# Rework of the latent-attention (MLA) rotary layout, query up-projection accumulation and score scheduling by head pairs

A Trainium2 kernel in Tile, reviewed for correctness before it was run.

## The reference

~~~python
import math
import jax
import jax.numpy as jnp
from jax import lax
import numpy as np
D_MODEL = 2048
BATCH = 1
SEQ = 256
DEPTH = 2
DIFF_HEADS = 8
DIFF_HEAD_DIM = 64
DIFF_WIDTH = DIFF_HEADS * 2 * DIFF_HEAD_DIM
PARTIAL_ROPE_DIM = DIFF_HEAD_DIM // 4
MLA_HEADS = 8
MLA_Q_RANK = 512
MLA_KV_RANK = 256
MLA_NOPE_DIM = 128
MLA_ROPE_DIM = 64
MLA_V_DIM = 128
MLA_WIDTH = MLA_HEADS * MLA_V_DIM
IN_SIZES = (DIFF_WIDTH, DIFF_WIDTH, DIFF_WIDTH, MLA_Q_RANK, MLA_KV_RANK, MLA_ROPE_DIM, D_MODEL, D_MODEL)
IN_COLS = 3 * DIFF_WIDTH + MLA_Q_RANK + MLA_KV_RANK + MLA_ROPE_DIM + 2 * D_MODEL
D_FF = -((-8 * D_MODEL) // (3 * 256)) * 256
PLE_DIM = 256
ROPE_THETA = 500000.0
Q_BLOCK = 128
NORM_EPS = 1e-6
SUBLN_EPS = 1e-5
kernel_name = 'hybrid_diffattn_mla_gated_encoder'
def rmsnorm(x, g, eps=NORM_EPS):
    xf = x.astype(jnp.float32)
    y = xf * lax.rsqrt(jnp.mean(xf * xf, axis=-1, keepdims=True) + eps)
    return (y * g.astype(jnp.float32)).astype(x.dtype)
def rope_tables(positions, dim):
    inv_freq = ROPE_THETA ** (-jnp.arange(0, dim, 2, dtype=jnp.float32) / dim)
    ang = positions.astype(jnp.float32)[..., None] * inv_freq
    return jnp.cos(ang), jnp.sin(ang)
def apply_rope(x, cos, sin):
    x1, x2 = jnp.split(x.astype(jnp.float32), 2, axis=-1)
    c = cos[:, :, None, :]
    s = sin[:, :, None, :]
    return jnp.concatenate([x1 * c - x2 * s, x2 * c + x1 * s], axis=-1).astype(x.dtype)
def apply_partial_rope(x, cos, sin):
    return jnp.concatenate([apply_rope(x[..., :PARTIAL_ROPE_DIM], cos, sin), x[..., PARTIAL_ROPE_DIM:]], axis=-1)
def to_blocks(t):
    b, s = t.shape[:2]
    return jnp.swapaxes(t.reshape((b, s // Q_BLOCK, Q_BLOCK) + t.shape[2:]), 0, 1)
def from_blocks(t):
    t = jnp.swapaxes(t, 0, 1)
    return t.reshape((t.shape[0], t.shape[1] * t.shape[2]) + t.shape[3:])
def diff_attention(q, k, v, lam):
    b, s = q.shape[:2]
    qh = q.reshape(b, s, DIFF_HEADS, 2, DIFF_HEAD_DIM)
    kh = k.reshape(b, s, DIFF_HEADS, 2, DIFF_HEAD_DIM)
    scale = DIFF_HEAD_DIM ** -0.5
    def one_block(qb):
        scores = jnp.einsum('bqhcd,bkhcd->bhcqk', qb, kh).astype(jnp.float32) * scale
        probs = jax.nn.softmax(scores, axis=-1)
        weights = probs[:, :, 0] - lam * probs[:, :, 1]
        return jnp.einsum('bhqk,bkhe->bqhe', weights.astype(v.dtype), v)
    return from_blocks(lax.map(one_block, to_blocks(qh)))
def latent_attention(q_nope, q_rope, k_nope, k_rope, v):
    scale = (MLA_NOPE_DIM + MLA_ROPE_DIM) ** -0.5
    def one_block(qs):
        qn, qr = qs
        scores = (jnp.einsum('bqhd,bkhd->bhqk', qn, k_nope).astype(jnp.float32)
                  + jnp.einsum('bqhr,bkr->bhqk', qr, k_rope).astype(jnp.float32)) * scale
        probs = jax.nn.softmax(scores, axis=-1)
        return jnp.einsum('bhqk,bkhd->bqhd', probs.astype(v.dtype), v)
    return from_blocks(lax.map(one_block, (to_blocks(q_nope), to_blocks(q_rope))))
def setup_inputs(seed: int = 0) -> dict:
    key = jax.random.key(seed)
    ks = iter(jax.random.split(key, 32))
    f32 = jnp.float32
    def w(shape, fan_in):
        return jax.random.normal(next(ks), shape, f32) * (fan_in ** -0.5)
    def gain(shape):
        return 1.0 + 0.02 * jax.random.normal(next(ks), shape, f32)
    x = jax.random.normal(next(ks), (BATCH, SEQ, D_MODEL), f32)
    p = jax.random.normal(next(ks), (DEPTH, BATCH, SEQ, PLE_DIM), f32)
    offsets = jax.random.randint(next(ks), (BATCH, 1), 0, SEQ, dtype=jnp.int32)
    positions = jnp.arange(SEQ, dtype=jnp.int32)[None, :] + offsets
    return {
        'x': x,
        'p': p,
        'positions': positions,
        'g_mix': gain((DEPTH, D_MODEL)),
        'w_in': w((DEPTH, D_MODEL, IN_COLS), D_MODEL),
        'lambda_q1': 0.1 * jax.random.normal(next(ks), (DEPTH, DIFF_HEAD_DIM), f32),
        'lambda_k1': 0.1 * jax.random.normal(next(ks), (DEPTH, DIFF_HEAD_DIM), f32),
        'lambda_q2': 0.1 * jax.random.normal(next(ks), (DEPTH, DIFF_HEAD_DIM), f32),
        'lambda_k2': 0.1 * jax.random.normal(next(ks), (DEPTH, DIFF_HEAD_DIM), f32),
        'g_subln': gain((DEPTH, 2 * DIFF_HEAD_DIM)),
        'g_q_latent': gain((DEPTH, MLA_Q_RANK)),
        'w_q_up': w((DEPTH, MLA_Q_RANK, MLA_HEADS * (MLA_NOPE_DIM + MLA_ROPE_DIM)), MLA_Q_RANK),
        'g_kv_latent': gain((DEPTH, MLA_KV_RANK)),
        'w_kv_up': w((DEPTH, MLA_KV_RANK, MLA_HEADS * (MLA_NOPE_DIM + MLA_V_DIM)), MLA_KV_RANK),
        'w_branch_diff': w((DEPTH, DIFF_WIDTH, D_MODEL), DIFF_WIDTH),
        'w_branch_mla': w((DEPTH, MLA_WIDTH, D_MODEL), MLA_WIDTH),
        'w_out': w((DEPTH, D_MODEL, D_MODEL), D_MODEL),
        'g_ffn': gain((DEPTH, D_MODEL)),
        'w_gate_up': w((DEPTH, D_MODEL, 2 * D_FF), D_MODEL),
        'w_down': w((DEPTH, D_FF, D_MODEL), D_FF),
        'w_ple_in': w((DEPTH, PLE_DIM, D_MODEL), PLE_DIM),
        'g_ple': gain((DEPTH, D_MODEL)),
        'w_ple_gate': w((DEPTH, D_MODEL, D_MODEL), D_MODEL),
        'g_final': gain((D_MODEL,)),
    }
def reference(x, p, positions, g_mix, w_in, lambda_q1, lambda_k1, lambda_q2, lambda_k2, g_subln,
              g_q_latent, w_q_up, g_kv_latent, w_kv_up, w_branch_diff, w_branch_mla, w_out,
              g_ffn, w_gate_up, w_down, w_ple_in, g_ple, w_ple_gate, g_final):
    f32 = jnp.float32
    b, s, _ = x.shape
    cos_p, sin_p = rope_tables(positions, PARTIAL_ROPE_DIM)
    cos_m, sin_m = rope_tables(positions, MLA_ROPE_DIM)
    split_at = [int(c) for c in np.cumsum(IN_SIZES)[:-1]]
    for i in range(DEPTH):
        lam_init = 0.8 - 0.6 * math.exp(-0.3 * i)
        h = rmsnorm(x, g_mix[i])
        z = h @ w_in[i]
        dq, dk, dv, cq, ckv, kr, ga, gb = jnp.split(z, split_at, axis=-1)
        dq = apply_partial_rope(dq.reshape(b, s, 2 * DIFF_HEADS, DIFF_HEAD_DIM), cos_p, sin_p)
        dk = apply_partial_rope(dk.reshape(b, s, 2 * DIFF_HEADS, DIFF_HEAD_DIM), cos_p, sin_p)
        dv = dv.reshape(b, s, DIFF_HEADS, 2 * DIFF_HEAD_DIM)
        lam = (jnp.exp(jnp.sum(lambda_q1[i].astype(f32) * lambda_k1[i].astype(f32)))
               - jnp.exp(jnp.sum(lambda_q2[i].astype(f32) * lambda_k2[i].astype(f32))) + lam_init)
        od = diff_attention(dq, dk, dv, lam)
        od = rmsnorm(od, g_subln[i], SUBLN_EPS) * (1.0 - lam_init)
        y_diff = od.reshape(b, s, DIFF_WIDTH) @ w_branch_diff[i]
        qf = (rmsnorm(cq, g_q_latent[i]) @ w_q_up[i]).reshape(b, s, MLA_HEADS, MLA_NOPE_DIM + MLA_ROPE_DIM)
        q_nope = qf[..., :MLA_NOPE_DIM]
        q_rope = apply_rope(qf[..., MLA_NOPE_DIM:], cos_m, sin_m)
        kvf = (rmsnorm(ckv, g_kv_latent[i]) @ w_kv_up[i]).reshape(b, s, MLA_HEADS, MLA_NOPE_DIM + MLA_V_DIM)
        k_nope = kvf[..., :MLA_NOPE_DIM]
        v_mla = kvf[..., MLA_NOPE_DIM:]
        k_rope = apply_rope(kr[:, :, None, :], cos_m, sin_m)[:, :, 0, :]
        om = latent_attention(q_nope, q_rope, k_nope, k_rope, v_mla)
        y_mla = om.reshape(b, s, MLA_WIDTH) @ w_branch_mla[i]
        merged = jax.nn.sigmoid(ga) * y_diff + jax.nn.sigmoid(gb) * y_mla
        x = x + merged @ w_out[i]
        gu = rmsnorm(x, g_ffn[i]) @ w_gate_up[i]
        gate, up = jnp.split(gu, 2, axis=-1)
        x = x + (jax.nn.silu(gate) * up) @ w_down[i]
        e = p[i] @ w_ple_in[i]
        x = x + jax.nn.sigmoid(rmsnorm(x, g_ple[i]) @ w_ple_gate[i]) * e
    return rmsnorm(x, g_final)
_drawn_inputs = setup_inputs
def setup_inputs(seed=0):
    import zlib
    import numpy as np
    out = dict(_drawn_inputs(seed))
    spreads = {}
    factors = {'g_mix': 3.196,
     'g_subln': 5.048,
     'g_q_latent': 8.0,
     'g_kv_latent': 8.0,
     'g_ffn': 3.364,
     'g_ple': 153.422,
     'g_final': 23.891}
    for name, (base, spread) in spreads.items():
        noise = np.random.default_rng([zlib.crc32(name.encode()), seed]).standard_normal(out[name].shape)
        drawn = base * np.exp(spread * noise) if base else spread * noise
        out[name] = jnp.asarray(drawn.astype(out[name].dtype))
    for name, factor in factors.items():
        out[name] = (out[name] * factor).astype(out[name].dtype)
    return out
~~~

## The kernel before

This version passed the check below.

~~~python
import itertools
import math
from contextlib import ExitStack
import numpy as np
import concourse.bass as bass
import concourse.tile as tile
from concourse import mybir
from concourse._compat import with_exitstack
from concourse.masks import make_identity
F32 = mybir.dt.float32
F32R = mybir.dt.float32r
I32 = mybir.dt.int32
AF = mybir.ActivationFunctionType
ALU = mybir.AluOpType
AX = mybir.AxisListType
P = 128
T = 256
DM = 2048
NC = DM // P
DEPTH = 2
DH = 8
MH = 8
QR = 512
KVR = 256
DFF = 5632
NF = DFF // P
PLE = 256
THETA = 500000.0
EPS = 1e-6
SUB_EPS = 1e-5
MLA_SCALE = (128 + 64) ** -0.5
FF_PARTS = ((0, 14), (14, 28), (28, 44))
PT = 8
W_BUFS = 4
WARM = 8
BOTH = 6
PAD = 96 - 64 - 8
STEP = 48
NO_SYNC = mybir.DependencyInfo(mybir.DependencyClass.NoSync, mybir.DependencyReason.DATA)
TWO_PI = 2.0 * math.pi
C1 = 6.28125
C2 = float(np.float32(math.floor((TWO_PI - C1) * 2.0**20) / 2.0**20))
C3 = float(np.float32(TWO_PI - C1 - C2))
ROUND = 12582912.0
PI_IN = float(np.nextafter(np.float32(math.pi), np.float32(0)))
@with_exitstack
def encoder(ctx, tc, x, p, positions, cols, lams, wq, wk, wv, wcq, wckv, wkr, wga, wgb,
            w_q_up, w_kn, w_v, w_bd, w_bm, w_out, w_gate, w_up, w_down, w_pin, w_pg, rope_c, out):
    nc = tc.nc
    V, A, PE = nc.vector, nc.scalar, nc.tensor
    PSUM = bass.MemoryType.PSUM
    pool = lambda name, bufs=1, **k: ctx.enter_context(tc.tile_pool(name=name, bufs=bufs, **k))
    const = pool("const")
    wts = pool("wts")
    tmp = pool("tmp")
    stat = pool("stat")
    ps_mm = pool("ps_mm", 4, space=PSUM)
    ps_s = pool("ps_s", 2, space=PSUM)
    ps_at = pool("ps_at", 2, space=PSUM)
    def scratch(tag, bufs, n=T):
        return tmp.tile([P, n], F32, tag=tag, name=tag, bufs=bufs)
    def bank(ps=ps_at, tag="at", name="at", shape=(P, 2 * T)):
        return ps.tile(list(shape), F32, tag=tag, name=name)
    def tt(o, a, b, op):
        return V.tensor_tensor(out=o, in0=a, in1=b, op=op)
    def stt(o, a, s, b, op0, op1):
        return V.scalar_tensor_tensor(out=o, in0=a, scalar=s, in1=b, op0=op0, op1=op1)
    def ts(o, a, s1, s2, op0, op1=ALU.bypass):
        return V.tensor_scalar(out=o, in0=a, scalar1=s1, scalar2=s2, op0=op0, op1=op1)
    ua = [const.tile([P, 2 * T], F32R, name=f"ua{j}") for j in range(NC)]
    ub = [const.tile([P, 2 * T], F32R, name=f"ub{j}") for j in range(NC)]
    def slot(name):
        return lambda j, dt=F32: const.tile([P, 2, T], dt, tag=f"{name}{j}", name=f"{name}{j}")
    fa, fb, fc = slot("fa"), slot("fb"), slot("fc")
    def operand(t):
        return t.rearrange("p c t -> p (c t)")
    xT = const.tile([P, NC, T], F32, name="xT")
    gcol = const.tile([P, cols.shape[1] + PAD], F32, name="gcol")[:, : cols.shape[1]]
    rc = const.tile([P, rope_c.shape[1]], F32, name="rc")
    nc.scalar.dma_start(gcol, cols)
    off = {}
    at = 0
    for name, n in COLS:
        off[name] = at
        at += n
    def g(name, i=0):
        return gcol[:, off[name] + i : off[name] + i + 1]
    ident = const.tile([P, P], F32, name="ident")
    make_identity(nc, ident)
    ones_r = const.tile([P, P], F32R, name="ones")
    ones = ones_r.bitcast(F32)
    V.memset(ones, 1.0)
    times = const.tile([P, 6], F32, name="times")
    for k in range(6):
        nc.gpsimd.memset(times[:, k : k + 1], 64.0 * 0.25 ** (k % 3) * (EPS if k > 2 else 1.0 / DM))
    swap, swaps, halves = (rc[:, 4 + j * P : 4 + (j + 1) * P] for j in range(3))
    aside = [fa(j) for j in range(5)]
    posi = aside[0][:, 0, :].bitcast(I32)
    posf = aside[0][:, 1, :]
    def tables():
        V.tensor_copy(posf, posi)
        got = []
        for i, name in enumerate("pm"):
            ang, k, r, a = (aside[j + i][:, m, :] for j in (1, 3) for m in range(2))
            ts(ang, posf, rc[:, 2 * i : 2 * i + 1], None, ALU.mult)
            ts(k, ang, 1.0 / TWO_PI, ROUND, ALU.mult, ALU.add)
            ts(k, k, ROUND, None, ALU.subtract)
            stt(r, k, -C1, ang, ALU.mult, ALU.add)
            stt(r, k, -C2, r, ALU.mult, ALU.add)
            stt(r, k, -C3, r, ALU.mult, ALU.add)
            ts(r, r, PI_IN, -PI_IN, ALU.min, ALU.max)
            stt(a, r, -1.0, r, ALU.mult, ALU.min)
            ts(a, a, math.pi / 2, None, ALU.add)
            cs = const.tile([P, T], F32, name="cos_" + name)
            sn = const.tile([P, T], F32, name="sin_" + name)
            A.activation(cs, a, AF.Sin)
            A.activation(sn, r, AF.Sin)
            ts(sn, sn, rc[:, 2 * i + 1 : 2 * i + 2], None, ALU.mult)
            got += [cs, sn]
        return got
    neg_lam = const.tile([P, DEPTH], F32, name="neg_lam")
    gsub = const.tile([P, DEPTH], F32, name="gsub")
    lam_s = const.tile([P, DEPTH, 2], F32, name="lam_s")
    lam_in = tmp.tile([P, 2, T], F32, tag="E", name="lam_in", bufs=2).rearrange("p l (f d) -> p l f d", f=4)
    def small_loads():
        for o, i in (
            (rc, rope_c),
            (posi, positions.to_broadcast([P, T])),
            (lam_in, lams.to_broadcast([P, DEPTH * 256]).rearrange("p (l f d) -> p l f d", l=DEPTH, f=4)),
        ):
            tc.keep_in_program_order(nc.sync.dma_start(o, i))
    def lambdas():
        prs = fb(2)
        for i in range(DEPTH):
            lam_init = 0.8 - 0.6 * math.exp(-0.3 * i)
            pr = prs[:, i, :128].rearrange("p (f d) -> p f d", f=2)
            tt(pr, lam_in[:, i, 0:2, :], lam_in[:, i, 2:4, :], ALU.mult)
            V.tensor_reduce(out=lam_s[:, i, :], in_=pr, axis=AX.X, op=ALU.add)
            A.activation(lam_s[:, i, :], lam_s[:, i, :], AF.Exp)
            tt(neg_lam[:, i : i + 1], lam_s[:, i, 1:2], lam_s[:, i, 0:1], ALU.subtract)
            ts(neg_lam[:, i : i + 1], neg_lam[:, i : i + 1], -lam_init, None, ALU.add)
            ts(gsub[:, i : i + 1], g("g_subln", i), 1.0 - lam_init, None, ALU.mult)
    def piece(src, n, high=0, low=0):
        w = wts.tile([P, PT * P], F32, tag="w32", name="w32", bufs=W_BUFS)
        lo = wts.tile([P, PT * P + 64], F32R, tag="wlo", name="wlo", bufs=3)[:, low : low + PT * P]
        if not step:
            step.append(wts.tile([P, STEP], F32, tag="step", name="step", bufs=1))
            nc.gpsimd.memset(step[0], 0.0)
        hi = wts.tile([P, PT * P + 64], F32R, tag="whi", name="whi", bufs=3)[:, high : high + PT * P]
        m = n * P
        dst = w[:, :m]
        if len(src.shape) == 3:
            dst = dst.rearrange("p (a b) -> p a b", a=src.shape[1])
        nc.sync.dma_start(dst, src)
        last_split[:] = A.activation(hi[:, :m], w[:, :m], AF.Copy), tt(lo[:, :m], w[:, :m], hi[:, :m].bitcast(F32), ALU.subtract)
        if chores:
            with after_splits():
                chores.pop(0)()
        return hi, lo
    def squared(c):
        for j in range(c // 2, c // 2 + 2):
            sq0.append(fb(j))
            A.activation(sq0[j], xT[:, 2 * j : 2 * j + 2, :], AF.Square)
            if j:
                tt(sq0[0], sq0[0], sq0[j], ALU.add)
    last_split, last_mm, chores, sq0, step = [], [], [], [], []
    def after_splits():
        stack = ExitStack()
        for i in last_split:
            stack.enter_context(tc.issue_after(i.ins))
        return stack
    def emit(acc, hi, lo, at, us, first, last, inside=None):
        for j, u in enumerate(us):
            s, start, stop = slice((at + j) * P, (at + j + 1) * P), first and j == 0, last and j == len(us) - 1
            lead = PE.matmul(acc, hi[:, s], u, start=start, stop=False)
            if inside and inside[0] == j:
                with tc.issue_after(lead.ins):
                    inside[1]()
            rest = PE.matmul(acc[:, T:], lo[:, s], u[:, :T], start=False, stop=stop)
            if inside and inside[0] == j:
                tc.keep_in_program_order(rest)
    def product(src, us, inside=None):
        acc = bank(ps_mm, "mm", "mm")
        n = len(us)
        for a in range(0, n, PT):
            m = min(PT, n - a)
            hi, lo = piece(src[:, a * P : (a + m) * P], m)
            emit(acc, hi, lo, 0, us[a : a + m], a == 0, a + m == n, inside and (inside[0] - a, inside[1]))
        return acc
    def pair(src, us):
        n = len(us)
        hi, lo = piece(src.rearrange("n p m -> p n m"), 2 * n)
        for j in range(2):
            acc = bank(ps_mm, "mm", "mm")
            emit(acc, hi, lo, j * n, us, True, True)
            yield acc
    def joined(acc, o=None):
        t = scratch("join", 3)
        A.activation(t, acc[:, T:], AF.Copy)
        o = scratch("a", 4) if o is None else o
        tt(o, acc[:, :T], t, ALU.add)
        return o
    def split(u, src, gain=None):
        hi, lo = u[:, :T], u[:, T:]
        if gain is None:
            return A.activation(hi, src, AF.Copy), tt(lo, src, hi.bitcast(F32), ALU.subtract)
        return A.activation(hi, src, AF.Copy, scale=gain), stt(lo, src, gain, hi.bitcast(F32), ALU.mult, ALU.subtract)
    def rsqrt(src, n, eps, width):
        v, y, a = (stat.tile([P, 2 * DH], F32, tag="r" + s, name="r" + s, bufs=2)[:, :width] for s in "vya")
        ts(v, src, 1.0 / n, eps, ALU.mult, ALU.add)
        ts(y.bitcast(I32), v.bitcast(I32), -0.5, 1597463007.0, ALU.mult, ALU.add)
        for _ in range(3):
            stt(a, y, -0.5, y, ALU.mult, ALU.mult)
            tt(a, a, v, ALU.mult)
            stt(y, a, 1.5, y, ALU.add, ALU.mult)
        return y
    def rsqrt_column(src, y, tag):
        c = stat.tile([P, 3], F32, tag="c" + tag, name="c" + tag, bufs=1)
        h = stat.tile([P, 1], F32, tag="h" + tag, name="h" + tag, bufs=1)
        yield stt(c, times[:, :3], src, times[:, 3:], ALU.mult, ALU.add)
        yield ts(y.bitcast(I32), c[:, 0:1].bitcast(I32), -0.5, 1597463007.0 - 2.0**31, ALU.mult, ALU.add)
        for k in range(3):
            yield stt(h, y, c[:, k : k + 1], y, ALU.mult, ALU.mult)
            yield stt(y, h, -3.0, y, ALU.add, ALU.mult)
    def square_into(acc, src, first):
        if first:
            A.activation(acc, src, AF.Square)
        else:
            sq = scratch("sq", 2)
            A.activation(sq, src, AF.Square)
            tt(acc, acc, sq, ALU.add)
    def in_parts(sums):
        u = stat.tile([P, 2 * T], F32R, tag="sums", name="sums", bufs=1)
        split(u, sums)
        return u
    def row_norm(u):
        s = bank()
        for j in range(2):
            PE.matmul(s[:, :T], ones_r, u[:, j * T : (j + 1) * T], start=j == 0, stop=j == 1)
        v, a = (scratch("sh", 2) for _ in range(2))
        y = stat.tile([P, T], F32, tag="row", name="row", bufs=2)
        ts(v, s[:, :T], 1.0 / DM, EPS, ALU.mult, ALU.add)
        ts(y.bitcast(I32), v.bitcast(I32), -0.5, 1597463007.0, ALU.mult, ALU.add)
        for _ in range(3):
            stt(a, y, -0.5, y, ALU.mult, ALU.mult)
            tt(a, a, v, ALU.mult)
            stt(y, a, 1.5, y, ALU.add, ALU.mult)
        return y
    def column(row):
        t = scratch("sh", 2)
        c = stat.tile([P, 2], F32, tag="rcol", name="rcol", bufs=1)
        for b in range(2):
            tt(t[:, b * P : (b + 1) * P], row[:, b * P : (b + 1) * P], ident, ALU.mult)
        V.tensor_reduce(out=c, in_=t.rearrange("p (b t) -> p b t", b=2), axis=AX.X, op=ALU.add)
        return c
    def norm(sums, n):
        s = bank()
        for j, a in enumerate(sums):
            for b in range(2):
                PE.matmul(s[:, b : b + 1], a[:, b * P : (b + 1) * P], ones[:, 0:1], start=j + b == 0, stop=j + b == len(sums))
        return rsqrt(s[:, 0:2], n, EPS, 2)
    def spread(col, copied=True):
        s = bank()
        for b in range(2):
            PE.matmul(s[:, b * P : (b + 1) * P], col[:, b : b + 1].to_broadcast([P, P]), ident, start=b == 0, stop=b == 1)
        if not copied:
            return s[:, :T]
        row = stat.tile([P, T], F32, tag="row", name="row", bufs=2)
        A.activation(row, s[:, :T], AF.Copy)
        return row
    def normed(sums, *products):
        rows, parts = [], in_parts(sums)
        inside = (13, lambda: rows.append(row_norm(parts))), None, None
        got = [joined(product(w, us, inside=i)) for (w, us), i in zip(products, inside)]
        return rows[0], got
    def squares():
        return stat.tile([P, T], F32, tag="ssq", name="ssq", bufs=2)
    def stream(us, gain):
        acc = squares()
        def add(c):
            split(us[c], xT[:, c, :], g(gain, c))
            square_into(acc, xT[:, c, :], c == 0)
        return acc, add
    def accumulate(n, acc):
        tt(xT[:, n, :], xT[:, n, :], acc[:, :T], ALU.add)
        tt(xT[:, n, :], xT[:, n, :], acc[:, T:], ALU.add)
    krs = [const.tile([P, 2 * T], F32R, name=f"kr{j}") for j in range(2)]
    for t in krs:
        nc.gpsimd.memset(t.bitcast(F32), 0.0)
    def rotated(a, c_, s_, o=None):
        r = bank()
        if o is None:
            PE.matmul(r[:, T:], halves, a, start=True, stop=True)
        PE.matmul(r[:, :T], swap if o is not None else swaps, a, start=True, stop=True)
        t = scratch("sh", 2)
        tt(t, r[:, :T], s_, ALU.mult)
        tt(a, a if o is not None else r[:, T:], c_, ALU.mult)
        tt(a, a, t, ALU.add)
        if o is None:
            for j, t in enumerate(krs):
                split(t[64 * j : 64 * j + 64], a[64 * j : 64 * j + 64])
        else:
            split(o, a)
    def narrow(src, us):
        acc = bank(ps_mm, "mm", "mm")
        w = wts.tile([P, PT * P], F32, tag="w32", name="w32", bufs=W_BUFS)
        nc.sync.dma_start(w, src)
        w = w.rearrange("p (c m) -> p c m", m=64)
        for a in range(0, NC, PT):
            both = wts.tile([P, PT * P + 64], F32R, tag="whi", name="whi", bufs=3)[:, : PT * P]
            hi, lo = (both.rearrange("p (c f m) -> p c f m", f=2, m=64)[:, :, f, :] for f in range(2))
            part = w[:, a : a + PT, :]
            A.activation(hi, part, AF.Copy)
            tt(lo, part, hi.bitcast(F32), ALU.subtract)
            for j in range(PT):
                PE.matmul(acc, both[:, j * P : (j + 1) * P], us[a + j], start=a + j == 0, stop=a + j == NC - 1)
        return acc
    def three(q, k):
        return [(q[:, :T], k[:, T:]), (q[:, T:], k[:, :T]), (q[:, :T], k[:, :T])]
    def scores(*maps):
        Ss = [bank(ps_s, "S", "S", (P, 2, T)) for _ in maps]
        for b in range(2):
            for j in range(len(maps[0])):
                for S, pairs in reversed(list(zip(Ss, maps))):
                    q, k = pairs[j]
                    PE.matmul(S[:, b, :], q[:, b * P : (b + 1) * P], k, start=j == 0, stop=j == len(pairs) - 1)
        return Ss
    def exps(S, E, scale):
        nm, sm, rs = (stat.tile([P, 2], F32, tag=t, name=t, bufs=4) for t in ("nm", "sm", "rsum"))
        V.tensor_reduce(out=nm, in_=S, axis=AX.X, op=ALU.max, negate=True)
        ts(nm, nm, scale, None, ALU.mult)
        for b in range(2):
            last_exp[0] = A.activation(E[:, b, :], S[:, b, :], AF.Exp, bias=nm[:, b : b + 1], scale=scale, accum_out=sm[:, b : b + 1])
        V.reciprocal(out=rs, in_=sm)
        return rs
    def turned(W, parts=False):
        tp = bank(shape=(P, 2, T))
        for kb in range(2):
            for b in range(2):
                PE.transpose(tp[:, kb, b * P : (b + 1) * P], W[:, b, kb * P : (kb + 1) * P], ident)
        wt = [tmp.tile([P, 2, T], F32R if parts else F32, tag="wt", name="wt", bufs=4) for _ in range(1 + parts)]
        A.activation(wt[0], tp, AF.Copy)
        if not parts:
            return wt[0]
        tt(wt[1], tp, wt[0].bitcast(F32), ALU.subtract)
        return wt
    def head(vals, kb, h):
        return vals[:, kb, h // 4, (h % 4) * P : (h % 4 + 1) * P]
    def weights(tag="E", dt=F32):
        return tmp.tile([P, 2, T], dt, tag=tag, name=tag, bufs=2)
    last_exp = [None]
    ROPE16 = [(j + 8) if j < 8 else (j - 8) if j < 16 else j for j in range(32)]
    def values(src, us, load=None):
        vals = stat.tile([P, 2, 2, 512], F32, tag="vals", name="vals", bufs=1)
        n = len(us)
        order = [(half, a, 2) for half in range(2) for a in range(0, n, 2)]
        if load:
            order = [(half, a, 1) for a in range(BOTH) for half in range(2)] + [s for s in order if s[1] >= BOTH]
        banks = {}
        for half, a, m in order:
            if a == 0:
                banks[half] = [bank(ps_mm, "mm", "mmv") for _ in range(2)]
            if load and not half:
                load(a, m)
            hi, lo = piece(src[half][:, a * 512 : (a + m) * 512], 4 * m, 32, 16)
            for j in range(m):
                s = slice(j * 512, (j + 1) * 512)
                for b in range(2):
                    xh = us[a + j][:, b * P : (b + 1) * P]
                    xl = us[a + j][:, T + b * P : T + (b + 1) * P]
                    PE.matmul(banks[half][b], xh, hi[:, s], start=a + j == 0, stop=False)
                    PE.matmul(banks[half][b], xl, hi[:, s], start=False, stop=False)
                    last_mm[:] = [PE.matmul(banks[half][b], xh, lo[:, s], start=False, stop=a + j == n - 1)]
            if half or a + m < n:
                yield
            if a + m == n:
                for b in range(2):
                    A.activation(vals[:, b, half, :], banks[half][b], AF.Copy)
                if not half:
                    yield vals
    A.activation(lam_s[:, 0, :], ones[:, 0:2], AF.Copy)
    warm = bank()
    for _ in range(WARM):
        PE.matmul(warm[:, :P], ones, ones, start=True, stop=True)
    def load(c, m):
        tc.keep_in_program_order(nc.sync.dma_start(xT[:, c : c + m, :], x[:, c : c + m, :]))
        if c + m == NC:
            small_loads()
        for j in range(c, c + m):
            split(ua[j], xT[:, j, :], g("g_mix0", j))
    for L in range(DEPTH):
        steps = values(wv[L], ua, None if L else load)
        for vd in steps:
            if L == 0 and vd is not None:
                chores.extend(lambda c=c: squared(c) for c in range(0, NC, 4))
                for _ in range(4):
                    next(steps)
                with after_splits():
                    tt(sq0[0][:, 0, :], sq0[0][:, 0, :], sq0[0][:, 1, :], ALU.add)
                    parts_ = in_parts(sq0[0][:, 0, :])
                    R = row_norm(parts_)
                    next(steps)
                    rcol = column(R)
                    cos_p, sin_p, cos_m, sin_m = tables()
                    lambdas()
                break
            if L:
                parts_ = in_parts(acc)
                next(steps)
                R = row_norm(parts_)
                next(steps)
                rcol = column(R)
                break
        for v in steps:
            vd = vd if v is None else v
        for b in range(2):
            ts(vd[:, b], vd[:, b], rcol[:, b : b + 1], None, ALU.mult)
        cr, sr, crm, srm = (t[:, j, :] for t in (fc(0), fc(1)) for j in range(2))
        for o, t in ((cr, cos_p), (sr, sin_p), (crm, cos_m), (srm, sin_m)):
            tt(o, t, R, ALU.mult)
        qk = [(ub[h], operand(fa(h, F32R))) for h in range(DH)]
        def queries_keys(h, *inside):
            for which, w in enumerate((wq, wk)):
                a = joined(product(w[L, h], ua, inside=(8, inside[which]) if inside else None))
                sh = scratch("sh", 2)
                V.stream_shuffle(sh, a, ROPE16)
                tt(sh, sh, sr, ALU.mult)
                tt(a, a, cr, ALU.mult)
                tt(a, a, sh, ALU.add)
                split(qk[h][which], a)
        cq, ckv = ub[8:12], ub[12:14]
        qn, kn, qr = [], [], ub[14:]
        def latent(us, w, raws):
            ss = squares()
            for c in range(len(us)):
                tt(raws[c], joined(product(w[L, c], ua)), R, ALU.mult)
                square_into(ss, raws[c], c == 0)
            return ss
        def latent_norm(us, gain, raws, col):
            rl = spread(col)
            for c in range(len(us)):
                stt(raws[c], raws[c], g(f"{gain}{L}", c), rl, ALU.mult, ALU.mult)
                split(us[c], raws[c])
        def keys_up(n):
            for acc in pair(w_kn[L, n : n + 2], ckv):
                kn.append(operand(fb(len(kn), F32R)))
                split(kn[-1], joined(acc))
        def queries_up(n):
            for acc in pair(w_q_up[L, n : n + 2], cq):
                if n < MH:
                    qn.append(operand(fa(len(qn), F32R)))
                    split(qn[-1], joined(acc))
                else:
                    if n > MH:
                        qr.append(operand(fc(len(qr) - 2, F32R)))
                    at = qr[len(qr) - 1] if n > MH else qr[ropes[0]]
                    rotated(joined(acc), cos_m, sin_m, at)
                    ropes[0] += 1
        ropes = [0]
        raws = [t[:, m, :] for t in (fb(5), fb(6), fb(7)) for m in range(2)]
        rq, rkv = raws[:4], raws[4:]
        skv = latent(ckv, wckv, rkv)
        sq = latent(cq, wcq, rq)
        lcols = []
        queries_keys(0, lambda: lcols.append(norm([skv], KVR)), lambda: lcols.append(norm([sq], QR)))
        queries_keys(1, lambda: latent_norm(ckv, "g_kv_latent", rkv, lcols[0]), lambda: latent_norm(cq, "g_q_latent", rq, lcols[1]))
        def beside():
            for h in range(2, DH):
                if h < 6:
                    keys_up(2 * h - 4)
                elif h == 7:
                    rotated(joined(narrow(wkr[L], ua)), crm, srm)
                yield
                queries_keys(h)
                yield
            settle(0)
            for n in (8, 0, 2, 10):
                queries_up(n)
                yield
            settle(4)
            for n in (4, 6):
                queries_up(n)
        def gate(w, store, n):
            tt(store(n), joined(product(w[L, n], ua)), R, ALU.mult)
        def gate_a(n):
            if n % 2 == 0:
                gas.append(fa(n // 2))
            return gas[n // 2][:, n % 2, :]
        def gate_b(n):
            if n % 2 == 0:
                gbs.append(fb(n // 2))
            return gbs[n // 2][:, n % 2, :]
        gas, gbs = [], []
        def sigmoid(sg):
            si = A.activation(sg, sg, AF.Sigmoid)
            tc.add_manual_dep(si.ins, last_exp[0].ins.name, NO_SYNC, reason="one change of tables")
        fill = beside()
        od, ods = [], ub[:8]
        ssd = stat.tile([P, 2 * DH], F32, tag="ssd", name="ssd", bufs=1)
        def diff_weights(h):
            q, k = qk[h]
            E = [weights(), weights("E1")]
            halves = [slice(c * 64, (c + 1) * 64) for c in range(2)]
            r = [exps(S, e, 0.125) for S, e in zip(scores(*(three(q[d], k[d]) for d in halves)), E)]
            ts(r[1], r[1], neg_lam[:, L : L + 1], None, ALU.mult)
            for b in range(2):
                A.activation(E[0][:, b, :], E[0][:, b, :], AF.Copy, scale=r[0][:, b : b + 1])
                stt(E[0][:, b, :], E[1][:, b, :], r[1][:, b : b + 1], E[0][:, b, :], ALU.mult, ALU.add)
            return E[0]
        def diff_out(h, W):
            wt = turned(W)
            yield
            o = bank()
            for b in range(2):
                for kb in range(2):
                    PE.matmul(o[:, b * P : (b + 1) * P], wt[:, kb, b * P : (b + 1) * P], head(vd, kb, h), start=kb == 0, stop=kb == 1)
            f = fa(h)
            od.append(f[:, 0, :])
            A.activation(od[h], o[:, :T], AF.Copy)
            for b in range(2):
                A.activation(f[:, 1, :P], od[h][:, b * P : (b + 1) * P], AF.Square, accum_out=ssd[:, 2 * h + b : 2 * h + b + 1])
        def settle(h0):
            rd = rsqrt(ssd[:, 2 * h0 : 2 * h0 + 8], P, SUB_EPS, 8)
            for h in range(h0, h0 + 4):
                t = bank()
                for b in range(2):
                    o, j = od[h][:, b * P : (b + 1) * P], 2 * (h - h0) + b
                    ts(o, o, rd[:, j : j + 1], None, ALU.mult)
                    PE.transpose(t[:, b * P : (b + 1) * P], o, ident)
                split(ods[h], t[:, :T], gsub[:, L : L + 1])
        def pipelined(weigh, put, heads, step):
            W = weigh(0)
            for h in range(heads):
                step()
                nxt = weigh(h + 1) if h + 1 < heads else None
                out = put(h, W)
                next(out)
                step()
                next(out, None)
                W = nxt
        pipelined(diff_weights, diff_out, DH, lambda: next(fill, None))
        for _ in fill:
            pass
        vm, = (v for v in values(w_v[L], ckv) if v is not None)
        oms = ub[8:]
        todo = iter(range(NC))
        def mla_weights(h):
            E = weights()
            S, = scores(three(qn[h], kn[h]) + three(qr[h // 2], krs[h % 2]))
            r = exps(S, E, MLA_SCALE)
            for b in range(2):
                ts(E[:, b, :], E[:, b, :], r[:, b : b + 1], None, ALU.mult)
            return E
        def mla_out(h, W):
            v = head(vm, slice(None), h)
            vs = weights("E1", F32R)
            vh, vl = vs[:, :, :P], vs[:, :, P:]
            A.activation(vh, v, AF.Copy)
            tt(vl, v, vh.bitcast(F32), ALU.subtract)
            wh, wl = turned(W, True)
            yield
            o = bank()
            for kb in range(2):
                for j, (a, b) in enumerate(((vh, wh), (vh, wl), (vl, wh))):
                    PE.matmul(o[:, :T], a[:, kb, :], b[:, kb, :], start=kb + j == 0, stop=kb + j == 3)
            split(oms[h], o[:, :T])
        pipelined(mla_weights, mla_out, MH, lambda: gate(wga, gate_a, next(todo)))
        for n in range(NC):
            gate(wgb, gate_b, n)
        ms = ua
        for n in range(NC):
            ga, gb = (t[n // 2][:, n % 2, :] for t in (gas, gbs))
            sigmoid(ga)
            sigmoid(gb)
            yd = joined(product(w_bd[L, n], ods))
            tt(yd, yd, ga, ALU.mult)
            ym = joined(product(w_bm[L, n], oms))
            tt(ym, ym, gb, ALU.mult)
            tt(yd, yd, ym, ALU.add)
            split(ms[n], yd)
        acc, add = stream(ub, f"g_ffn{L}")
        for n in range(NC):
            accumulate(n, product(w_out[L, n], ms))
            add(n)
        R, pre = normed(acc, (w_gate[L, 0], ub), (w_up[L, 0], ub), (w_gate[L, 1], ub))
        pT, es = ua[14:], []
        raw = fb(0)
        nc.scalar.dma_start(raw, p[L])
        for c in range(2):
            split(pT[c], raw[:, c, :])
        for part, (f0, f1) in enumerate(FF_PARTS):
            for f in range(f0, f1):
                a = pre.pop(0) if pre else joined(product(w_gate[L, f], ub))
                tt(a, a, R, ALU.mult)
                s = scratch("sig", 2)
                A.activation(s, a, AF.Sigmoid)
                tt(a, a, s, ALU.mult)
                tt(a, a, R, ALU.mult)
                b = pre.pop(0) if pre else joined(product(w_up[L, f], ub))
                tt(b, b, a, ALU.mult)
                split(ua[f - f0], b)
            last = part == len(FF_PARTS) - 1
            if last:
                acc, add = stream(ub, f"g_ple{L}")
            for n in range(NC):
                accumulate(n, product(w_down[L, n][:, f0 * P : f1 * P], ua[: f1 - f0]))
                if part == 1 and n % 2 == 0:
                    es.append(fa(n // 2))
                    for j, acc_ in enumerate(pair(w_pin[L, n : n + 2], pT)):
                        joined(acc_, es[-1][:, j, :])
                if last:
                    add(n)
        R, pre = normed(acc, *((w_pg[L, n], ub) for n in range(3)))
        final = L == DEPTH - 1
        if final:
            acc = squares()
            def add(n):
                square_into(acc, xT[:, n, :], n == 0)
                A.activation(xT[:, n, :], xT[:, n, :], AF.Copy, scale=g("g_final", n))
        else:
            acc, add = stream(ua, f"g_mix{L + 1}")
        for n in range(NC - 2 * final):
            a = pre.pop(0) if pre else joined(product(w_pg[L, n], ub))
            tt(a, a, R, ALU.mult)
            s = scratch("sig", 2)
            A.activation(s, a, AF.Sigmoid)
            tt(s, s, es[n // 2][:, n % 2, :], ALU.mult)
            tt(xT[:, n, :], xT[:, n, :], s, ALU.add)
            add(n)
    def halves_of(t):
        return t.rearrange("p (h t) -> p h t", h=2)
    ends = (NC - 2, NC - 1)
    whole = {NC - 2: PT, NC - 1: 1}
    parts, banks, tiles_ = {}, {}, {}
    def matmul(*args, **kw):
        return tc.keep_in_program_order(PE.matmul(*args, **kw))
    for n in ends:
        parts[n] = [piece(w_pg[L, n][:, a * P : (a + PT) * P], PT) for a in (0, PT)]
        m = banks[n, 0] = bank(ps_mm, "mm", "mm")
        for j, u in enumerate(ub):
            w, (hi, lo) = slice(j % PT * P, (j % PT + 1) * P), parts[n][j // PT]
            if j < whole[n]:
                matmul(m, hi[:, w], u, start=j == 0, stop=False)
            else:
                matmul(halves_of(m)[:, :, :P], hi[:, w], halves_of(u)[:, :, :P], start=False, stop=False)
            matmul(m[:, T:], lo[:, w], u[:, :T], start=False, stop=j == NC - 1)
    for n in ends:
        m = banks[n, 1] = bank(ps_mm, "mm", "mm")
        for j in range(whole[n], NC):
            w = slice(j % PT * P, (j % PT + 1) * P)
            matmul(halves_of(m[:, :T]), parts[n][j // PT][0][:, w], halves_of(ub[j])[:, :, P:], start=j == whole[n], stop=j == NC - 1)
        tiles_[n] = [scratch(tag, bufs) for tag, bufs in (("join", 3), ("a", 4), ("sig", 2))]
    gains = []
    sqs = [scratch("sq", 2) for _ in range(2)]
    cols_ = [stat.tile([P, 1], F32, tag=f"fin{b}", name=f"fin{b}", bufs=1) for b in range(2)]
    def features(n, b):
        t = slice(b * P, (b + 1) * P)
        m, (rest, *buffers) = banks[n, 0], tiles_[n]
        a, s = (x[:, t] for x in buffers)
        first = n == NC - 2
        if b == 0:
            A.activation(rest if first else rest[:, :P], m[:, T:] if first else m[:, T : 3 * P], AF.Copy)
            if first:
                yield tt(rest, m[:, :T], rest, ALU.add)
                yield tt(a, rest[:, :P], R[:, t], ALU.mult)
            else:
                yield tt(a, m[:, :P], rest[:, :P], ALU.add)
                yield tt(a, a, R[:, t], ALU.mult)
        else:
            if not first:
                yield tt(rest[:, P:], m[:, P:T], rest[:, P:], ALU.add)
            m = banks[n, 1]
            yield tt(a, m[:, P:T], rest[:, P:], ALU.add)
            yield tt(a, m[:, :P], a, ALU.add)
            yield tt(a, a, R[:, t], ALU.mult)
        sigmoid_ = A.activation(s, a, AF.Sigmoid)
        if b == 0 and not first:
            with tc.issue_after(sigmoid_.ins):
                A.activation(rest[:, P:], m[:, 3 * P :], AF.Copy)
        yield tt(s, s, es[n // 2][:, n % 2, t], ALU.mult)
        x_ = xT[:, n, t]
        i = tt(x_, x_, s, ALU.add)
        A.activation(sqs[b][:, n % 2 * P : (n % 2 + 1) * P], x_, AF.Square)
        gains.append(A.activation(x_, x_, AF.Copy, scale=g("g_final", n)))
        yield i
    def transposed(b, q, into, c0=0, c1=4):
        for c in range(c0, c1):
            tc.keep_in_program_order(PE.transpose(into[:, c * P : (c + 1) * P], xT[:, 4 * q + c, b * P : (b + 1) * P], ident))
        return into
    def factors(b):
        s = bank()
        for j, a in enumerate((acc[:, b * P : (b + 1) * P], sqs[b][:, :P], sqs[b][:, P:])):
            matmul(s[:, 0:1], a, ones[:, 0:1], start=j == 0, stop=j == 2)
        return rsqrt_column(s[:, 0:1], cols_[b], f"fin{b}")
    def scaled(o, src, col, engine):
        if engine is A:
            A.activation(o, src, AF.Copy, scale=col)
        else:
            ts(o, src, col, None, ALU.mult)
    def store(b, q, srcs, col, engines):
        o = wts.tile([P, PT * P], F32, tag="w32", name="w32", bufs=W_BUFS)[:, : len(srcs) * 2 * T]
        for k, (src, engine) in enumerate(zip(srcs, engines)):
            scaled(o[:, k * 2 * T : (k + 1) * 2 * T], src, col, engine)
        tc.keep_in_program_order(nc.sync.dma_start(out[b, :, q * 2 * T : (q + len(srcs)) * 2 * T], o))
    def S_bank():
        return operand(bank(ps_s, "S", "S", (P, 2, T)))
    def mm_bank():
        return bank(ps_mm, "mm", "mm")
    def steps(which, n):
        for _ in range(n):
            tc.keep_in_program_order(next(which))
    for _ in features(NC - 2, 0):
        pass
    first, second, third = features(NC - 1, 0), features(NC - 2, 1), features(NC - 1, 1)
    for which, n in ((first, 2), (second, 1), (first, 2), (second, 2), (third, 3)):
        steps(which, n)
    column = factors(0)
    for which, n in ((column, 2), (third, 1), (column, 2), (second, 1), (column, 1), (second, 1), (column, 1), (third, 1), (column, 1), (third, 1), (column, 1)):
        steps(which, n)
    t0 = [transposed(0, q, get()) for q, get in enumerate((S_bank, S_bank, mm_bank, mm_bank))]
    t1 = [transposed(1, q, mm_bank()) for q in range(2)]
    steps(factors(1), 8)
    t1.append(transposed(1, 2, bank()))
    store(0, 0, t0[:1], cols_[0], (A,))
    with tc.issue_after(gains[-1].ins):
        for q, m in ((1, 1), (2, 2)):
            store(0, q, t0[q : q + m], cols_[0], (A, A))
    t1.append(transposed(1, 3, S_bank()))
    for q in (0, 2):
        store(1, q, t1[q : q + 2], cols_[1], (V, A))
COLS = [("g_mix0", 16), ("g_mix1", 16), ("g_ffn0", 16), ("g_ffn1", 16), ("g_ple0", 16), ("g_ple1", 16), ("g_final", 16),
        ("g_q_latent0", 4), ("g_q_latent1", 4), ("g_kv_latent0", 2), ("g_kv_latent1", 2), ("g_subln", 2)]
def rope_constants():
    c = np.zeros((P, 4 + 3 * P), np.float32)
    f32 = np.float32
    for base, dim in ((0, 16), (2, 64)):
        inv = f32(THETA) ** (-np.arange(0, dim, 2, dtype=f32) / f32(dim))
        for q in range(P):
            d = q % 64
            if d < dim:
                c[q, base] = inv[d % (dim // 2)]
                c[q, base + 1] = -1.0 if d < dim // 2 else 1.0
    for q in range(P):
        c[q, 4 + (q ^ 32)] = 1.0
        for m in (q, q ^ 64):
            c[q, 4 + P + (m ^ 32)] = 1.0
            c[q, 4 + 2 * P + m] = 1.0
    return c
def tiles(w):
    d, k, n = w.shape
    w = w.reshape(d, k // P, P, n // P, P).transpose(0, 3, 2, 1, 4)
    return np.ascontiguousarray(w).reshape(d, n // P, P, k)
def wide(w):
    d, k, n = w.shape
    w = w.reshape(d, k // P, P, n // 512, 512).transpose(0, 3, 2, 1, 4)
    return np.ascontiguousarray(w).reshape(d, n // 512, P, k // P * 512)
def columns(v):
    return v.reshape(-1, P).T
def laid_out(a):
    a = {k: np.asarray(v) for k, v in a.items()}
    w_in = a["w_in"]
    cut = np.cumsum([0, 1024, 1024, 1024, QR, KVR, 64, DM, DM])
    z = [w_in[:, :, cut[j] : cut[j + 1]] for j in range(8)]
    up = a["w_q_up"].reshape(DEPTH, QR, MH, 192)
    kv = a["w_kv_up"].reshape(DEPTH, KVR, MH, 256)
    flat = lambda w: w.reshape(w.shape[0], w.shape[1], -1)
    named = {f"{n}{i}": a[n][i] for n in ("g_mix", "g_ffn", "g_ple", "g_q_latent", "g_kv_latent") for i in range(DEPTH)}
    named["g_final"] = a["g_final"]
    named["g_subln"] = a["g_subln"]
    return {
        "x": np.ascontiguousarray(a["x"][0].T.reshape(NC, P, T).transpose(1, 0, 2)),
        "p": np.ascontiguousarray(a["p"][:, 0].transpose(0, 2, 1).reshape(DEPTH, 2, P, T).transpose(0, 2, 1, 3)),
        "positions": np.ascontiguousarray(a["positions"]),
        "cols": np.ascontiguousarray(np.concatenate([columns(named[n]) for n, _ in COLS], axis=1)),
        "lams": np.ascontiguousarray(np.stack([a["lambda_q1"], a["lambda_q2"], a["lambda_k1"], a["lambda_k2"]], axis=1).reshape(1, -1)),
        "wq": tiles(z[0]), "wk": tiles(z[1]), "wv": wide(z[2]), "wcq": tiles(z[3]), "wckv": tiles(z[4]),
        "wkr": np.ascontiguousarray(z[5].reshape(DEPTH, NC, P, 64).transpose(0, 2, 1, 3)).reshape(DEPTH, P, NC * 64), "wga": tiles(z[6]), "wgb": tiles(z[7]),
        "w_q_up": tiles(np.concatenate([flat(up[..., :128]), flat(up[..., 128:])], axis=2)),
        "w_kn": tiles(flat(kv[..., :128])), "w_v": wide(flat(kv[..., 128:])),
        "w_bd": tiles(a["w_branch_diff"]), "w_bm": tiles(a["w_branch_mla"]), "w_out": tiles(a["w_out"]),
        "w_gate": tiles(a["w_gate_up"][:, :, :DFF]), "w_up": tiles(a["w_gate_up"][:, :, DFF:]),
        "w_down": tiles(a["w_down"]), "w_pin": tiles(a["w_ple_in"]), "w_pg": tiles(a["w_ple_gate"]),
        "rope_c": rope_constants(),
    }
def kernel(**inputs):
    import concourse.bacc as bacc
    from concourse.bass_utils import run_bass_kernel_spmd
    nc = bacc.Bacc("TRN2", target_bir_lowering=False, num_devices=1, dynamic_dma_scratch_size=8192)
    arrays, args = {}, []
    for name, a in laid_out(inputs).items():
        arrays[f"in_{name}"] = a
        args.append(nc.dram_tensor(f"in_{name}", a.shape, mybir.dt.from_np(a.dtype), kind="ExternalInput").ap())
    args.append(nc.dram_tensor("out_y", (2, P, DM), F32, kind="ExternalOutput").ap())
    with tile.TileContext(nc, schedule_with_timeline_sim=True) as tc:
        encoder(tc, *args)
    r = run_bass_kernel_spmd(nc, [arrays], core_ids=[0])
    y = r.results[0]["out_y"]
    return np.ascontiguousarray(y).reshape(1, T, DM)
~~~

## The change

The rotary features of the MLA queries and keys are permuted on the host so that each rotation partner lies 16 rows away inside a 32-row group. A Vector `stream_shuffle` can then replace the matmul with a swap matrix. The query up-projection now sums its three split products in one half bank, so no join is needed. MLA scores are computed for two heads at a time: the rotary part runs as two 64-row matmuls on separate row halves, against one key tile that holds the same key in both halves.

~~~diff
--- before.py
+++ after.py
@@ -92,9 +92,9 @@
     V.memset(ones, 1.0)
     times = const.tile([P, 6], F32, name="times")
     for k in range(6):
         nc.gpsimd.memset(times[:, k : k + 1], 64.0 * 0.25 ** (k % 3) * (EPS if k > 2 else 1.0 / DM))
-    swap, swaps, halves = (rc[:, 4 + j * P : 4 + (j + 1) * P] for j in range(3))
+    halves = rc[:, 4 : 4 + P]
     aside = [fa(j) for j in range(5)]
     posi = aside[0][:, 0, :].bitcast(I32)
     posf = aside[0][:, 1, :]
     def tables():
@@ -186,14 +186,21 @@
             m = min(PT, n - a)
             hi, lo = piece(src[:, a * P : (a + m) * P], m)
             emit(acc, hi, lo, 0, us[a : a + m], a == 0, a + m == n, inside and (inside[0] - a, inside[1]))
         return acc
-    def pair(src, us):
+    def pair(src, us, one=False):
         n = len(us)
         hi, lo = piece(src.rearrange("n p m -> p n m"), 2 * n)
         for j in range(2):
             acc = bank(ps_mm, "mm", "mm")
-            emit(acc, hi, lo, j * n, us, True, True)
+            if one:
+                acc = acc[:, :T]
+                for k, u in enumerate(us):
+                    s = slice((j * n + k) * P, (j * n + k + 1) * P)
+                    for i, (w, x_) in enumerate(((hi, u[:, T:]), (hi, u[:, :T]), (lo, u[:, :T]))):
+                        PE.matmul(acc, w[:, s], x_, start=k + i == 0, stop=k + i == n + 1)
+            else:
+                emit(acc, hi, lo, j * n, us, True, True)
             yield acc
     def joined(acc, o=None):
         t = scratch("join", 3)
         A.activation(t, acc[:, T:], AF.Copy)
@@ -283,23 +290,22 @@
         return acc, add
     def accumulate(n, acc):
         tt(xT[:, n, :], xT[:, n, :], acc[:, :T], ALU.add)
         tt(xT[:, n, :], xT[:, n, :], acc[:, T:], ALU.add)
-    krs = [const.tile([P, 2 * T], F32R, name=f"kr{j}") for j in range(2)]
-    for t in krs:
-        nc.gpsimd.memset(t.bitcast(F32), 0.0)
+    kr = const.tile([P, 2 * T], F32R, name="kr")
     def rotated(a, c_, s_, o=None):
-        r = bank()
         if o is None:
-            PE.matmul(r[:, T:], halves, a, start=True, stop=True)
-        PE.matmul(r[:, :T], swap if o is not None else swaps, a, start=True, stop=True)
+            r = bank()[:, :T]
+            PE.matmul(r, halves, a, start=True, stop=True)
+        else:
+            r, a = a, scratch("a", 4)
         t = scratch("sh", 2)
-        tt(t, r[:, :T], s_, ALU.mult)
-        tt(a, a if o is not None else r[:, T:], c_, ALU.mult)
+        V.stream_shuffle(t, r, SWAP16)
+        tt(t, t, s_, ALU.mult)
+        tt(a, r, c_, ALU.mult)
         tt(a, a, t, ALU.add)
         if o is None:
-            for j, t in enumerate(krs):
-                split(t[64 * j : 64 * j + 64], a[64 * j : 64 * j + 64])
+            split(kr, a)
         else:
             split(o, a)
     def narrow(src, us):
         acc = bank(ps_mm, "mm", "mm")
@@ -348,8 +354,9 @@
         return vals[:, kb, h // 4, (h % 4) * P : (h % 4 + 1) * P]
     def weights(tag="E", dt=F32):
         return tmp.tile([P, 2, T], dt, tag=tag, name=tag, bufs=2)
     last_exp = [None]
+    SWAP16 = [(j + 16) % 32 for j in range(32)]
     ROPE16 = [(j + 8) if j < 8 else (j - 8) if j < 16 else j for j in range(32)]
     def values(src, us, load=None):
         vals = stat.tile([P, 2, 2, 512], F32, tag="vals", name="vals", bufs=1)
         n = len(us)
@@ -445,17 +452,17 @@
             for acc in pair(w_kn[L, n : n + 2], ckv):
                 kn.append(operand(fb(len(kn), F32R)))
                 split(kn[-1], joined(acc))
         def queries_up(n):
-            for acc in pair(w_q_up[L, n : n + 2], cq):
+            for acc in pair(w_q_up[L, n : n + 2], cq, True):
                 if n < MH:
                     qn.append(operand(fa(len(qn), F32R)))
-                    split(qn[-1], joined(acc))
+                    split(qn[-1], acc)
                 else:
                     if n > MH:
                         qr.append(operand(fc(len(qr) - 2, F32R)))
                     at = qr[len(qr) - 1] if n > MH else qr[ropes[0]]
-                    rotated(joined(acc), cos_m, sin_m, at)
+                    rotated(acc, cos_m, sin_m, at)
                     ropes[0] += 1
         ropes = [0]
         raws = [t[:, m, :] for t in (fb(5), fb(6), fb(7)) for m in range(2)]
         rq, rkv = raws[:4], raws[4:]
@@ -543,18 +550,33 @@
             pass
         vm, = (v for v in values(w_v[L], ckv) if v is not None)
         oms = ub[8:]
         todo = iter(range(NC))
-        def mla_weights(h):
-            E = weights()
-            S, = scores(three(qn[h], kn[h]) + three(qr[h // 2], krs[h % 2]))
-            r = exps(S, E, MLA_SCALE)
+        def mla_weights(m):
+            hs = 2 * m, 2 * m + 1
+            Ss = [bank(ps_s, "S", "S", (P, 2, T)) for _ in hs]
+            terms = [(S, b, q, k) for S, h in zip(Ss, hs) for b in range(2) for q, k in three(qn[h], kn[h])]
+            rows = slice(0, 64), slice(64, P)
             for b in range(2):
-                ts(E[:, b, :], E[:, b, :], r[:, b : b + 1], None, ALU.mult)
-            return E
+                for pairs in zip(*(three(qr[m][r], kr[r]) for r in rows)):
+                    terms += [(S, b, q, k) for S, (q, k) in zip(Ss, pairs)]
+            done = []
+            for i, (S, b, q, k) in enumerate(terms):
+                with ExitStack() as stack:
+                    if done:
+                        stack.enter_context(tc.issue_after(done[-1].ins))
+                    done.append(PE.matmul(S[:, b, :], q[:, b * P : (b + 1) * P], k, start=i in (0, 6), stop=i > 21))
+            got = []
+            for S, tag in zip(Ss, ("E", "E1")):
+                E = weights(tag)
+                r = exps(S, E, MLA_SCALE)
+                for b in range(2):
+                    ts(E[:, b, :], E[:, b, :], r[:, b : b + 1], None, ALU.mult)
+                got.append(E)
+            return got
         def mla_out(h, W):
             v = head(vm, slice(None), h)
-            vs = weights("E1", F32R)
+            vs = weights("vs", F32R)
             vh, vl = vs[:, :, :P], vs[:, :, P:]
             A.activation(vh, v, AF.Copy)
             tt(vl, v, vh.bitcast(F32), ALU.subtract)
             wh, wl = turned(W, True)
@@ -563,9 +585,20 @@
             for kb in range(2):
                 for j, (a, b) in enumerate(((vh, wh), (vh, wl), (vl, wh))):
                     PE.matmul(o[:, :T], a[:, kb, :], b[:, kb, :], start=kb + j == 0, stop=kb + j == 3)
             split(oms[h], o[:, :T])
-        pipelined(mla_weights, mla_out, MH, lambda: gate(wga, gate_a, next(todo)))
+        nxt = mla_weights(0)
+        for m in range(MH // 2):
+            Ws = nxt
+            gate(wga, gate_a, next(todo))
+            nxt = mla_weights(m + 1) if m + 1 < MH // 2 else None
+            for k, W in enumerate(Ws):
+                if k:
+                    gate(wga, gate_a, next(todo))
+                out_ = mla_out(2 * m + k, W)
+                next(out_)
+                gate(wga, gate_a, next(todo))
+                next(out_, None)
         for n in range(NC):
             gate(wgb, gate_b, n)
         ms = ua
         for n in range(NC):
@@ -729,23 +762,22 @@
     for q in (0, 2):
         store(1, q, t1[q : q + 2], cols_[1], (V, A))
 COLS = [("g_mix0", 16), ("g_mix1", 16), ("g_ffn0", 16), ("g_ffn1", 16), ("g_ple0", 16), ("g_ple1", 16), ("g_final", 16),
         ("g_q_latent0", 4), ("g_q_latent1", 4), ("g_kv_latent0", 2), ("g_kv_latent1", 2), ("g_subln", 2)]
+LATENT_ORDER = [q // 32 * 16 + q % 16 + q % 32 // 16 * 32 for q in range(64)]
 def rope_constants():
-    c = np.zeros((P, 4 + 3 * P), np.float32)
+    c = np.zeros((P, 4 + P), np.float32)
     f32 = np.float32
     for base, dim in ((0, 16), (2, 64)):
         inv = f32(THETA) ** (-np.arange(0, dim, 2, dtype=f32) / f32(dim))
         for q in range(P):
-            d = q % 64
+            d = q % 64 if dim < 64 else LATENT_ORDER[q % 64]
             if d < dim:
                 c[q, base] = inv[d % (dim // 2)]
                 c[q, base + 1] = -1.0 if d < dim // 2 else 1.0
     for q in range(P):
-        c[q, 4 + (q ^ 32)] = 1.0
         for m in (q, q ^ 64):
-            c[q, 4 + P + (m ^ 32)] = 1.0
-            c[q, 4 + 2 * P + m] = 1.0
+            c[q, 4 + m] = 1.0
     return c
 def tiles(w):
     d, k, n = w.shape
     w = w.reshape(d, k // P, P, n // P, P).transpose(0, 3, 2, 1, 4)
@@ -773,10 +805,10 @@
         "positions": np.ascontiguousarray(a["positions"]),
         "cols": np.ascontiguousarray(np.concatenate([columns(named[n]) for n, _ in COLS], axis=1)),
         "lams": np.ascontiguousarray(np.stack([a["lambda_q1"], a["lambda_q2"], a["lambda_k1"], a["lambda_k2"]], axis=1).reshape(1, -1)),
         "wq": tiles(z[0]), "wk": tiles(z[1]), "wv": wide(z[2]), "wcq": tiles(z[3]), "wckv": tiles(z[4]),
-        "wkr": np.ascontiguousarray(z[5].reshape(DEPTH, NC, P, 64).transpose(0, 2, 1, 3)).reshape(DEPTH, P, NC * 64), "wga": tiles(z[6]), "wgb": tiles(z[7]),
-        "w_q_up": tiles(np.concatenate([flat(up[..., :128]), flat(up[..., 128:])], axis=2)),
+        "wkr": np.ascontiguousarray(z[5][:, :, LATENT_ORDER].reshape(DEPTH, NC, P, 64).transpose(0, 2, 1, 3)).reshape(DEPTH, P, NC * 64), "wga": tiles(z[6]), "wgb": tiles(z[7]),
+        "w_q_up": tiles(np.concatenate([flat(up[..., :128]), flat(up[..., 128:][..., LATENT_ORDER])], axis=2)),
         "w_kn": tiles(flat(kv[..., :128])), "w_v": wide(flat(kv[..., 128:])),
         "w_bd": tiles(a["w_branch_diff"]), "w_bm": tiles(a["w_branch_mla"]), "w_out": tiles(a["w_out"]),
         "w_gate": tiles(a["w_gate_up"][:, :, :DFF]), "w_up": tiles(a["w_gate_up"][:, :, DFF:]),
         "w_down": tiles(a["w_down"]), "w_pin": tiles(a["w_ple_in"]), "w_pg": tiles(a["w_ple_gate"]),
~~~

## The check

The check is the build for the chip, then a run in the instruction-level simulator with its race detector on. The run must end, and the outputs must be finite and agree with the reference within bounds. The ways it can end:

A. it passes
B. a data race: two accesses to the same memory (SBUF, PSUM or DRAM) that nothing orders, a PSUM bank conflict among them
C. a semaphore race: a wait that different increments can meet, or an increment or clear that is not ordered with a wait and can change what the wait sees
D. deadlock or hang: instructions wait on each other for ever, whether the build finds the cycle, the simulator stops, or the run times out
E. NaN or inf turns up in an output or on the way
F. wrong values: finite, but they differ from the reference by more than the check allows
G. a read of memory that was never written or still holds another tile's data, or an access out of bounds
H. the build refuses the kernel: no space, an operand or instruction that the hardware rules do not allow, or a check of the builder such as low-precision accumulation
I. the chip stops the program with an error

## The review, before the run

**Rotary layout.** `LATENT_ORDER` maps rows 0-15, 16-31, 32-47 and 48-63 to features 0-15, 32-47, 16-31 and 48-63. Row q and row q±16 therefore hold features d and d±32, which is the pairing `SWAP16` makes. The swap is its own inverse, so the direction of the mask does not matter. `rope_constants` takes frequency and sign from the same `d`. `wkr` and the last 512 columns of `w_q_up` use the same order, so the dot product is unchanged. Rows 64-127 repeat through `q % 64`.

**Key.** `narrow` leaves hi products on rows 0-63 and lo products on 64-127. `halves` (ones at q and q^64) sums them onto both halves. `split(kr, a)` writes all 128 rows, so the dropped memset leaves no unwritten bytes. The output `tt(a, r, c_, ALU.mult)` overwrites the matmul's operand, a tracked WAR. Each Vector op has one PSUM input. The VectorE page lists PSUM operands for the shuffle at the 1x rate, so a PSUM source looks legal.

**`pair(..., True)`.** With n=4, `start=k + i == 0` is true only at (0,0) and `stop=k + i == n + 1` only at (3,2). The three terms are hi·lo, hi·hi and lo·hi. `split(qn[-1], acc)` then reads a `[P, T]` half bank.

**MLA score flags.** There are 24 terms: 0-5 go to S0, 6-11 to S1, and 12-23 alternate S0 and S1. Starts at 0 and 6 are the first writes of each bank. Term 3 (S0, b=1) carries no start and finds its bits clear, because term 0 cleared the whole bank, as the PSUM page states. The passing `spread` already relies on this. Stops at 22 and 23 are the last write of each bank. The `issue_after` chain fixes the order on PE.

**Row halves.** Rows 0-63 always write S0 and rows 64-127 always write S1, so two row tiles never share a bank. `qr[m]` holds head 2m on the lower rows and 2m+1 on the upper, matching `hs`. The diff scores already run 64-row matmuls this way.

**Slots.**
- `S` has 2 slots. Pair m+1 needs pair m's `exps` to finish, and those are emitted earlier.
- `E` and `E1` have 2 each. Pair m+1 is live beside pair m, and pair m+2 is emitted after both `mla_out` calls of pair m.
- `vs` has its own tag with 2 slots, so it no longer competes with `E1`.

**`fa` reuse.** `gate_a` takes `fa(n//2)`, last held by `qn[n//2]`. Before `mla_weights(m+1)` gates 0..4m have been emitted, reaching `fa(2m)`, and its reader is in `mla_weights(m)`. The next three gates reach `fa(2m+1)`, also already read. There are four gates per pair over four pairs, exactly 16, so `todo` does not run out.

**Other reuse.** `oms[6]` and `oms[7]` overwrite `ub[14:]` at m=3, after `qr[0]` and `qr[1]` were read at m=0 and m=1. `fc(0)` and `fc(1)` become `qr` after the last use of `cr` to `srm`. Layer 1 rewrites the single `kr` after layer 0's reads in program order, which Tile tracks. The name `out_` avoids clobbering the output AP.

**SBUF space.** Per partition the change removes 1024 B (`rc`) and 2048 B (one `kr` tile) and adds 4096 B (`vs`), a net +1024 B. Counting every tag gives about 218,080 B before and 219,104 B after. 224 KiB less the 8 KiB scratch is 221,184 B, so about 2 KiB remains.

**Numerics.** The same three split products are kept, and the shuffle only moves values.

The least trusted places are the PSUM-source `stream_shuffle` and the thin SBUF margin. The arithmetic and the engine rules close both as far as the code shows.

A 0.87, B 0.02, C 0.01, D 0.03, E 0.01, F 0.02, G 0.01, H 0.03, I 0.00

Forecast: A

## The result

The version passed the check. It also gave the right result on a Trainium2 chip.

## Why

The rework held in the simulator and on a Trainium2 chip. No run with a part left out is shown, so the slips named below are read from the code and were not run.

**Accumulation flags of the paired scores.** The list `terms` has 24 entries. Entries 0-2 write S0 with b=0, 3-5 write S0 with b=1, and 6-11 do the same for S1. Entries 12-17 are the rotary terms for b=0 and 18-23 those for b=1, alternating S0 and S1. `start=i in (0, 6)` therefore marks one start per bank, on that bank's first write. Entry 3 has no start; it overwrites because entry 0 cleared the bits of the whole bank.

The old `scores` set `start=j == 0` once for each b. That was harmless, because all of b=0 was finished before b=1 began. In the new order the same rule would put a start on entry 3 while b=0 still waits for its rotary terms. On the chip, entry 12 would then overwrite the partial sum with no error raised. `stop=i > 21` falls on entries 22 and 23, the last write of each bank.

**Row halves.** `rows = slice(0, 64), slice(64, P)` replaces the zero-filled halves of the old `krs`. Both halves of `kr` now hold the same key, so a matmul over all 128 rows of `qr[m]` would add the rotary scores of two heads. The slices prevent that, and `zip(Ss, pairs)` sends lower rows to S0 and upper rows to S1. The two row tiles therefore write different banks.

**One permutation in three places.** `LATENT_ORDER` is applied to `wkr`, to the rotary columns of `w_q_up`, and to the frequency and sign in `rope_constants`. A dot product is unchanged only if query and key share the order, and the rotation is right only if the constants follow it. Omitting it in any one place would give finite wrong scores. Row q and row q±16 hold features d and d±32, so `SWAP16` finds each partner inside its group of 32 rows.

**Full write of `kr`.** The memset was removed. `halves` has ones at q and q^64, so the product fills all 128 rows, and `split(kr, a)` writes every one of them. A single half-row split into `kr` without the memset would have left the other 64 rows unwritten.

**Query up-projection.** With four chunks, `start=k + i == 0` holds only at (0,0) and `stop=k + i == n + 1` only at (3,2). The same three split products reach one half bank, so `joined` is not needed. The smaller terms now share an accumulator with the large one, and the check accepted the result.

**Reuse of tiles.** Before `mla_weights(m + 1)` the gates 0 to 4m have been emitted, so `gate_a` has reached `fa(2m)`, whose `qn` was read by `mla_weights(m)`. The first slot that the next pair still needs is `fa(2m+2)`, opened by gate 4m+4. That is the first gate of the next trip, after `mla_weights(m + 1)`. `E` and `E1` have two slots each, enough for the pair in use and the next one. The split values moved from `E1` to their own tag `vs`, so they do not take those slots.

**Open points.** The evidence does not settle whether the `issue_after` chain is needed for correctness or only fixes the alternation of row halves. The SBUF margin of about 2 KiB is a hand count; the build shows only that the tiles fit.

## On a chip

The Trainium skill's PSUM page says that different row tiles writing one bank and quadrant at the same time raise an error or silently give wrong sums, and nothing shown says whether the simulator models 64-row matmuls that overlap in time. The code keeps them in separate S banks, and the chip run shown was right. How many chip runs were made is not shown.

## The review in hindsight

The forecast of A was right. The deciding step was the expansion of the 24 terms, in particular "Term 3 (S0, b=1) carries no start and finds its bits clear, because term 0 cleared the whole bank". It closed the place where the new order could have lost partial sums. The count of gates against `fa` slots closed another risk.

Three points are weaker. The review called the PSUM-source shuffle likely legal from a rate table; the run is firmer evidence. It also did not say that the old per-b start would have failed under the new order, which is the main reason the flags had to change. Its SBUF totals were given to the byte without showing the sum, although the conclusion that the tiles fit was borne out.

## What to carry to other kernels

When matmuls that share a PSUM bank are reordered or interleaved, list them in issue order and check, for each bank and quadrant, that the first write carries a start and that no later start falls while a sum there is unfinished; a start clears the bits of the whole bank on the quadrants written, including those of a neighbour's unfinished sum. When feature order is permuted on the host, find every operand and constant that carries that order. When a zero-filled operand is replaced by row slices, check that all its rows are now written, and that concurrent row tiles go to different banks.
